# A change to a kernel

A Trainium2 kernel in Tile. Each change is traced through the code before it is run; then its result is given, and at the end why.

## The inputs

From the reference program:

~~~python
D_MODEL = 1024
BATCH = 1
SEQ = 512
DEPTH = 1
N_META = 16
BLOCK = 128
PAD = BLOCK - N_META
EPS = 1e-6
NEG = -1e30
SSD_INNER = 2 * D_MODEL
SSD_HEADDIM = 64
SSD_HEADS = SSD_INNER // SSD_HEADDIM
SSD_GROUPS = 4
SSD_HPG = SSD_HEADS // SSD_GROUPS
SSD_STATE = 128
SSD_CONV = 4
SSD_XBC = SSD_INNER + 2 * SSD_GROUPS * SSD_STATE
ATT_HEADS = 16
ATT_KV_HEADS = 2
ATT_HEADDIM = 64
ATT_GQ = ATT_HEADS // ATT_KV_HEADS
WINDOW = 128
ATT_Q = ATT_HEADS * ATT_HEADDIM
ATT_KV = ATT_KV_HEADS * ATT_HEADDIM
REL_BUCKETS = 32
REL_MAX_DIST = 128
D_FF = 2816
FFN_CONV = 3
N_BRANCH = 2
IN_WIDTHS = (SSD_INNER, SSD_XBC, SSD_HEADS, ATT_Q, ATT_KV, ATT_KV, D_MODEL, D_MODEL)
D_IN_PROJ = SSD_INNER + SSD_XBC + SSD_HEADS + ATT_Q + 2 * ATT_KV + N_BRANCH * D_MODEL
HG_HEADS = 8
HG_DIM = 128
HG_WIDTH = HG_HEADS * HG_DIM
HG_CHUNK = 32
MLA_HEADS = 8
QK_NOPE = 128
QK_ROPE = 64
QK_DIM = QK_NOPE + QK_ROPE
V_DIM = 128
Q_LORA = 3 * D_MODEL // 8
KV_LORA = D_MODEL // 4
Q_BLOCK = 128
def setup_inputs(seed=0):
    out = dict(first_inputs(seed))
    for name, value in second_inputs(seed + 1).items():
        if name != "x":
            out[name + "_2"] = value
    return out
def setup_inputs(seed=0):
    import zlib
    import numpy as np
    out = dict(_drawn_inputs(seed))
    spreads = {}
    factors = {'ssd_conv_b': 6.981,
     'attn_sinks': 8.0,
     'ffn_conv_b': 8.0,
     'norm_g_2': 5.985,
     'b_gate_2': 8.0,
     'lb_logits_2': 8.0,
     'hg_norm_g_2': 28.236,
     'q_a_g_2': 8.0,
     'kv_a_g_2': 8.0,
     'final_norm_g_2': 7.762}
    for name, (base, spread) in spreads.items():
        noise = np.random.default_rng([zlib.crc32(name.encode()), seed]).standard_normal(out[name].shape)
        drawn = base * np.exp(spread * noise) if base else spread * noise
        out[name] = __import__('jax').numpy.asarray(drawn.astype(out[name].dtype))
    for name, factor in factors.items():
        out[name] = (out[name] * factor).astype(out[name].dtype)
    return out
~~~

## The kernel

This version passes the check below. Parts that the changes do not touch are left out, as marked.

~~~python
import math
from contextlib import ExitStack
import numpy as np
import concourse.bacc as bacc
import concourse.bass as bass
import concourse.tile as tile
from concourse import mybir
from concourse._compat import with_exitstack
from concourse.bass_utils import run_bass_kernel_spmd
F32 = mybir.dt.float32
F32R = mybir.dt.float32r
BF16 = mybir.dt.bfloat16
I32 = mybir.dt.int32
U8 = mybir.dt.uint8
AF = mybir.ActivationFunctionType
ALU = mybir.AluOpType
AX = mybir.AxisListType
D = 1024
NT = 528
NO = 514
T0 = NT - NO
NX = 512
CH = 106
NCH = 5
NTP = CH * NCH
ROWS = 103
EPS = 1e-6
NEG = -1e30
NFF = 22
_PP = {}
# ... lines 31 to 38 left out
NPP = _n
_BP = {"dtb": NPP, "alog": NPP + 32, "sink": NPP + 64}
NBP = 80
class Ctx:
    pass
def split_hl(g, src, hi, lo, scale=None):
    nc = g.nc
    if scale is None:
        nc.scalar.activation(hi, src, AF.Copy)
        nc.vector.tensor_tensor(lo, src, hi.bitcast(F32), ALU.subtract)
    else:
        nc.scalar.activation(hi, src, AF.Copy, scale=scale)
        nc.vector.scalar_tensor_tensor(lo, src, scale, hi.bitcast(F32), ALU.mult, ALU.subtract)
def wload(g, src, nk=8, eng=None):
    nc = g.nc
    with g.tc.high_priority():
        raw = g.wp.tile([128, 1024], F32, name="wraw", tag="wraw", bufs=2)
        n = nk * 128
        nc.sync.dma_start(out=raw[:, :n], in_=src[:, :n])
        hi = g.wp.tile([128, 8, 128], F32R, name="whi", tag="whi", bufs=3)
        lo = g.wp.tile([128, 8, 128], F32R, name="wlo", tag="wlo", bufs=3)
        hf = hi.rearrange("p a b -> p (a b)")
        lf = lo.rearrange("p a b -> p (a b)")
# ... lines 62 to 64 left out
def gemm(g, ps, slots, rhs, c0, n):
    nc = g.nc
    last = len(slots) - 1
    for i, ((wh, wl), (uh, ul)) in enumerate(zip(slots, rhs)):
        a = uh[:, c0:c0 + n]
        b = ul[:, c0:c0 + n]
        nc.tensor.matmul(ps, wh, a, start=(i == 0), stop=False)
        nc.tensor.matmul(ps, wh, b, start=False, stop=False)
        nc.tensor.matmul(ps, wl, a, start=False, stop=(i == last))
def slots_of(units, sel=None):
    out = []
    for hi, lo in units:
        for k in range(8):
            out.append((hi[:, k, :], lo[:, k, :]))
    return out if sel is None else [out[i] for i in sel]
def rsqrt(g, x, p, n, scale, tag, eps=EPS):
    nc = g.nc
    ms = g.tiny.tile([128, 32], F32, name="rq_m", tag="rq_m", bufs=2)[:p, :n]
    u = g.tiny.tile([128, 32], F32, name="rq_u", tag="rq_u", bufs=2)[:p, :n]
    y = g.tiny.tile([128, 32], F32, name="rq_y", tag=f"rq_{tag}", bufs=2)[:p, :n]
    nc.vector.tensor_scalar(ms, x, scale, eps, ALU.mult, ALU.add)
    nc.vector.tensor_scalar(y.bitcast(I32), ms.bitcast(I32), -0.5, float(0x5F3759DF), ALU.mult, ALU.add)
    for _ in range(3):
        nc.vector.tensor_tensor(u, y, y, ALU.mult)
        nc.vector.scalar_tensor_tensor(u, u, -0.5, ms, ALU.mult, ALU.mult)
        nc.vector.scalar_tensor_tensor(y, u, 1.5, y, ALU.add, ALU.mult)
    return y
def psum(g, tag="t"):
    return g.pp.tile([128, 512], F32, name=f"ps_{tag}", tag=tag, bufs=g.psb[tag])
def bcast_rows(g, dst, y, rows, nchunk, ntok, fac=1.0, tag="t"):
    nc = g.nc
    per = 512 // rows
    for c0 in range(0, nchunk, per):
        c1 = min(nchunk, c0 + per)
        ps = psum(g, tag)
        for c in range(c0, c1):
            m = min(rows, ntok - c * rows)
            nc.tensor.matmul(ps[:, (c - c0) * rows:(c - c0) * rows + m], y[:m, c:c + 1].broadcast_to([m, 128]), g.ident[:m, :m], start=True, stop=True)
        e = min(ntok, c1 * rows)
        nc.scalar.activation(dst[:, c0 * rows:e], ps[:, :e - c0 * rows], AF.Copy, scale=fac)
class SumSq:
    def __init__(self, g, pool, rows, nchunk, ntok, tag="ssq", bufs=1, sqtag="sq", sqbufs=2):
        self.g, self.pool, self.rows, self.nchunk, self.ntok = g, pool, rows, nchunk, ntok
        self.tag, self.bufs, self.sqtag, self.sqbufs = tag, bufs, sqtag, sqbufs
        self.parts = []
    def add(self, src, scale=None):
# ... lines 111 to 116 left out
        tag, bufs = (self.sqtag, self.sqbufs) if self.parts else (self.tag, self.bufs)
        sq = self.pool.tile([128, w], F32, name="sq", tag=tag, bufs=bufs)
# ... lines 119 to 122 left out
    def sums(self, ptag="t"):
        nc = self.g.nc
        ps = psum(self.g, ptag)
        r = self.rows
        m = len(self.parts) - 1
        for i, t in enumerate(self.parts):
            for c in range(self.nchunk):
                nc.tensor.matmul(
                    ps[:r, c:c + 1], t[:, c * r:(c + 1) * r], self.g.ones[:, 0:1],
                    start=(i == 0 and c == 0), stop=(i == m and c == self.nchunk - 1))
        return ps[:r, :self.nchunk]
    def rstd(self, width, tag, ptag="t"):
        return rsqrt(self.g, self.sums(ptag), self.rows, self.nchunk, 1.0 / width, tag)
def pcol(g, name, i=0, n=1):
    return g.par[:, _PP[name] + i:_PP[name] + i + n]
def evac_mul(g, dst, ps_list, R, r0):
    o = 0
    for ps, n in ps_list:
        g.nc.vector.tensor_tensor(dst[:, o:o + n], ps[:, :n], R[:, r0 + o:r0 + o + n], ALU.mult)
        o += n
def proj(g, w, rhs, c0, halves, tag="g"):
    out = []
    sl = slots_of([w])[:len(rhs)]
    for n in halves:
        ps = psum(g, tag)
        gemm(g, ps[:, :n], sl, rhs, c0, n)
        out.append((ps, n))
        c0 += n
    return out
def scaled(g, pool, name, src, n, f):
    t = pool.tile([128, n], F32, name=name, tag=name)
    g.nc.vector.tensor_scalar(t, pcol(g, src, 0, n), f, None, ALU.mult)
    return t
H1 = (264, 264)
H2 = (258, 256)
def r3(t):
    return t.rearrange("p (c s) -> p c s", s=CH)
class Mixer:
    def __init__(self, g, mp):
        self.g, self.mp = g, mp
        self.nc = g.nc
        self.fills = []
    def fill(self, n):
        for _ in range(min(n, len(self.fills))):
            self.fills.pop(0)()
    def load(self):
        g, nc, mp = self.g, self.nc, self.mp
        self.R = mp.tile([128, NT], F32, name="R", tag="R")
        self.u = []
        with g.tc.tile_pool(name="ld", bufs=1, side="right", reuse_waits="tile") as lp:
            hs, acc = [], {}
            for k in range(8):
                h = lp.tile([128, NT], F32, name="h0", tag="h0", bufs=8)
# ... lines 176 to 180 left out
            for k, h in enumerate(hs):
                hi = mp.tile([128, NT], F32R, name=f"uh{k}", tag="uh", bufs=8)
                lo = mp.tile([128, NT], F32R, name=f"ul{k}", tag="ul", bufs=8)
# ... lines 184 to 186 left out
                sq = lp.tile([128, NT], F32, name="sq", tag=f"sq{k}")
# ... lines 188 to 203 left out
    def steps(self, wk, dp):
        g, nc = self.g, self.nc
        wd = [t.rearrange("p a b -> p (a b)") for t in self.w0]
        slots = [tuple(t[:, k * 32:k * 32 + 32] for t in wd) for k in range(8)]
        dtf = wk.tile([32, NTP], F32, name="dtf", tag="ec", bufs=2)
# ... lines 209 to 218 left out
        sm = lambda nm: wk.tile([128, NCH, 32], F32, name=nm, tag=nm, bufs=1)
# ... lines 220 to 240 left out
        ea = wk.tile([128, 32], F32, name="ea", tag="ea", bufs=1)
# ... lines 242 to 252 left out
        cst = wk.tile([32, NTP], F32, name="cst", tag="ec", bufs=2)
# ... lines 254 to 258 left out
        csd = dp.tile([32, NTP], F32, name="csd", tag="csd", bufs=1)
        nc.sync.dma_start(out=csd, in_=cst)
        self.dt, self.cs, self.dst, self.dec, self.csd = dt, cs, dst, dec, csd
    def conv_tile(self, wk, unit, ci, dest):
        g, nc = self.g, self.nc
        pl = proj(g, wload(g, g.a["w_in"][unit]), self.u, 0, H1)
        xr = wk.tile([128, 3 + NT], F32, name="xr", tag="xr", bufs=2)
        nc.gpsimd.memset(xr[:, 0:3], 0.0)
        evac_mul(g, xr[:, 3:], pl, self.R, 0)
        cv = wk.tile([128, NT], F32, name="cv", tag="cv", bufs=2)
# ... lines 269 to 275 left out
    def group_tiles(self, wk, gi):
        B = wk.tile([128, NTP], F32, name="B", tag="B", bufs=2)
        C = wk.tile([128, NTP], F32, name="C", tag="C", bufs=2)
        xs = [self.g.up.tile([128, NTP], F32, name="xs", tag="xs", bufs=8) for _ in range(4)]
        base = gi * 10
        jobs = [lambda: self.conv_tile(wk, base, 16 + gi, B), lambda: self.conv_tile(wk, base + 1, 20 + gi, C)]
        for i in range(4):
            jobs.append(lambda i=i: self.conv_tile(wk, base + 2 + i, gi * 4 + i, xs[i]))
        return (B, C, xs), jobs
    def group_start(self, wk, gi, tiles):
        g, nc = self.g, self.nc
        B, C, xs = tiles
        cbm = wk.tile([128, NTP], F32, name="cbm", tag="cbm", bufs=1)
# ... lines 289 to 297 left out
        bt = wk.tile([128, 4, 128], F32, name="bt", tag="bt", bufs=1)
# ... lines 299 to 303 left out
    def pair_a(self, wk, gi, i):
# ... lines 305 to 308 left out
        xd = wk.tile([128, NCH, 128], F32, name="xd", tag="xd", bufs=2)
# ... lines 310 to 318 left out
        xe = wk.tile([128, 4, 128], F32, name="xe", tag="xe", bufs=1)
# ... lines 320 to 323 left out
        for k in range(2):
            E = wk.tile([128, NTP], F32, name="E", tag="E", bufs=4)
# ... lines 326 to 332 left out
        ec = wk.tile([128, NTP], F32, name="ec", tag="ec", bufs=2)
# ... lines 334 to 339 left out
        S = wk.tile([128, 4, 128], F32, name="S", tag="S", bufs=2)
# ... lines 341 to 348 left out
    def pair_b(self, wk, gi, i, parts):
        g, nc = self.g, self.nc
        xd, Es, ec, S, C, x = parts
        pl = proj(g, wload(g, g.a["w_in"][gi * 10 + 6 + i]), self.u, T0, H2)
        z = wk.tile([128, NO], F32, name="z", tag="z", bufs=2)
        evac_mul(g, z, pl, self.R, T0)
        gt = wk.tile([128, NO], F32, name="gt", tag="gt", bufs=2)
# ... lines 356 to 361 left out
        y = wk.tile([128, NTP], F32, name="y", tag="y", bufs=1)
        dsk = pcol(g, "dskip", gi * 4 + i)
        for c0, c1 in ((0, 3), (3, 5)):
            yd = psum(g, "a")
            for c in range(c0, c1):
                for k in range(2):
                    nc.tensor.matmul(
                        yd[k * 64:k * 64 + 64, (c - c0) * CH:(c - c0 + 1) * CH], xd[:CH, c, k * 64:k * 64 + 64],
                        Es[k][:CH, c * CH:(c + 1) * CH], start=True, stop=True)
            cc = slice(c0 * CH, c1 * CH)
            nc.vector.scalar_tensor_tensor(y[:, cc], x[:, cc], dsk, yd[:, :(c1 - c0) * CH], ALU.mult, ALU.add)
        nc.gpsimd.tensor_tensor(y[:, CH:], y[:, CH:], ec[:, CH:], ALU.add)
# ... lines 374 to 378 left out
        hi = self.mp.tile([128, NO], F32R, name="yh", tag="yh", bufs=4)
        lo = self.mp.tile([128, NO], F32R, name="yl", tag="yl", bufs=4)
        split_hl(g, gt, hi, lo, pcol(g, "ssdn", gi * 4 + i))
        self.rhs.append((hi, lo))
    def group_end(self, wk, gi):
        g = self.g
        rg = self.ssq.rstd(2048.0, "g", "o")
        Rg = self.mp.tile([128, NO], F32, name="Rg", tag="Rg", bufs=2)
        bcast_rows(g, Rg, rg, ROWS, 5, NO, 0.5, "o")
        rhs = self.rhs
        return [lambda c2=c2: self.branch(wk, gi, c2, rhs, Rg) for c2 in range(4)]
    def branch(self, wk, gi, c2, rhs, Rg):
        g, nc = self.g, self.nc
        w = wload(g, g.a["w_ssd"][gi * 4 + c2])
        for k in range(2):
# ... lines 394 to 396 left out
            t = acc if gi == 0 else self.mp.tile([128, NO], F32, name="bt2", tag="bt2", bufs=2)
# ... lines 398 to 404 left out
    def kv_jobs(self):
        g, nc, mp = self.g, self.nc, self.mp
        base = 40
        self.kt = mp.tile([128, NT], F32, name="kt", tag="kt")
        self.vt = mp.tile([128, NT], F32, name="vt", tag="vt")
        self.qs = []
        def q(j):
            pl = proj(g, wload(g, g.a["w_in"][base + 2 + j]), self.u, T0, H2)
            t = g.up.tile([128, NTP], F32, name="q", tag="xs", bufs=8)
            o = 0
            for ps, n in pl:
                nc.vector.scalar_tensor_tensor(t[:, o:o + n], ps[:, :n], 0.125, self.R[:, T0 + o:T0 + o + n], ALU.mult, ALU.mult)
                o += n
            self.qs.append(t)
        return [
            lambda: evac_mul(g, self.kt, proj(g, wload(g, g.a["w_in"][base]), self.u, 0, H1), self.R, 0),
            lambda: evac_mul(g, self.vt, proj(g, wload(g, g.a["w_in"][base + 1]), self.u, 0, H1), self.R, 0),
        ] + [lambda j=j: q(j) for j in range(8)]
    def attention(self, wk, nfill):
        g, nc = self.g, self.nc
        kt, vt, qs = self.kt, self.vt, self.qs
        KO = (0, 144, 416, 688, 960)
        kx = wk.tile([128, 960], F32, name="kx", tag="kx")
        for b in range(4):
            t, n = (16, 128) if b == 0 else (16 + 128 * (b - 1), 256)
            nc.gpsimd.tensor_copy(kx[0:64, KO[b]:KO[b] + n], kt[0:64, t:t + n])
            nc.gpsimd.tensor_copy(kx[0:64, KO[b] + n:KO[b + 1]], kt[0:64, 0:16])
            if b:
                nc.gpsimd.tensor_copy(kx[64:128, KO[b]:KO[b] + 16], kt[64:128, 0:16])
                nc.gpsimd.tensor_copy(kx[64:128, KO[b] + 16:KO[b + 1]], kt[64:128, t:t + 256])
            else:
                nc.gpsimd.tensor_copy(kx[64:128, 0:144], kt[64:128, 0:144])
        half = (slice(0, 64), slice(64, 128))
        kh = [wk.tile([128, 960], F32R, name=f"kh{k}", tag=f"kh{k}") for k in range(2)]
        kl = wk.tile([128, 960], F32R, name="kl", tag="kl")
        for k in range(2):
            r = half[k]
            nc.scalar.activation(kh[k][r, :], kx[r, :], AF.Copy)
            nc.vector.tensor_tensor(kl[r, :], kx[r, :], kh[k][r, :].bitcast(F32), ALU.subtract)
            nc.vector.tensor_copy(kh[k][half[1 - k], :], kh[k][r, :].bitcast(F32))
        kbd = wk.tile([128, 32], F32, name="kbd", tag="kbd")
        nc.gpsimd.memset(kbd, 0.0)
        nc.gpsimd.tensor_copy(kbd[0:64, 0:16], kt[0:64, 0:16])
        nc.gpsimd.tensor_copy(kbd[64:128, 16:32], kt[64:128, 0:16])
        vtok = wk.tile([128, 4, 128], F32, name="vtok", tag="vtok")
        px = psum(g)
        for b in range(4):
            nc.tensor.transpose(px[:, b * 128:(b + 1) * 128], vt[:, 16 + b * 128:144 + b * 128], g.ident)
        nc.scalar.activation(vtok.rearrange("p a b -> p (a b)"), px, AF.Copy)
        vbd = wk.tile([128, 32], F32, name="vbd", tag="vbd")
        nc.gpsimd.memset(vbd, 0.0)
        nc.gpsimd.tensor_copy(vbd[0:64, 0:16], vt[0:64, 0:16])
        nc.gpsimd.tensor_copy(vbd[64:128, 16:32], vt[64:128, 0:16])
        vm = wk.tile([32, 128], F32, name="vm", tag="vm")
        px = psum(g)
        nc.tensor.transpose(px[:32, :128], vbd, g.ident)
        nc.scalar.activation(vm, px[:32, :128], AF.Copy)
        sink = g.par[:, _BP["sink"]:_BP["sink"] + 16]
        hb = wk.tile([2, 256], F32, name="hb", tag="hb")
        nc.sync.dma_start(out=hb, in_=g.a["bias_h"])
        ph = psum(g)
        for j in range(8):
            nc.tensor.matmul(ph[:2, j * 32:(j + 1) * 32], qs[j][:, 0:2], kbd, start=True, stop=True)
        sh = wk.tile([2, 256], F32, name="sh", tag="sh")
        nc.vector.tensor_tensor(sh, ph[:2, :256], hb, ALU.add)
        sh3 = sh.rearrange("p (h k) -> p h k", k=16)
        t1 = lambda nm: wk.tile([2, 16], F32, name=nm, tag=nm)
        mh, eh, rh = t1("mh"), t1("eh"), t1("rh")
        nc.vector.tensor_reduce(mh, sh3, axis=AX.X, op=ALU.max)
        nc.vector.tensor_tensor(mh, mh, sink[:2], ALU.max)
        nc.vector.tensor_tensor(sh3, sh3, mh.unsqueeze(2).broadcast_to([2, 16, 16]), ALU.subtract)
        nc.vector.tensor_tensor(eh, sink[:2], mh, ALU.subtract)
        nc.scalar.activation(sh, sh, AF.Exp)
        nc.scalar.activation(eh, eh, AF.Exp)
# ... lines 479 to 485 left out
        pth = wk.tile([32, 16], F32, name="pth", tag="pth")
        nc.vector.tensor_copy(pth, ph[:32, :16])
        ph = psum(g)
        for j in range(8):
            nc.tensor.matmul(ph[:, j * 2:j * 2 + 2], vm, pth[:, j * 2:j * 2 + 2], start=True, stop=True)
        halo = wk.tile([128, 16], F32, name="halo", tag="halo")
        nc.vector.tensor_copy(halo, ph[:, :16])
        def scores(j):
            q = qs[j]
            bias = wk.tile([128, 2, 272], F32, name="bias", tag="bias", bufs=2)
            bias0 = wk.tile([128, 2, 144], F32, name="bias0", tag="bias0", bufs=2)
            nc.sync.dma_start(out=bias, in_=g.a["bias"][j])
            nc.sync.dma_start(out=bias0, in_=g.a["bias0"][j])
            s = wk.tile([128, 4, 544], F32, name="s", tag="s", bufs=2)
            mx = wk.tile([128, 4, 2], F32, name="mx", tag="mx", bufs=2)
            sm = wk.tile([128, 4, 2], F32, name="sm", tag="sm", bufs=2)
            es = wk.tile([128, 4, 2], F32, name="es", tag="es", bufs=2)
            qx = []
            for k in range(2):
                t = wk.tile([128, 512], F32R, name="qx", tag=f"qx{k}", bufs=2)
                r = half[k]
                nc.scalar.activation(t[r, :], q[r, 2:NO], AF.Copy)
                nc.vector.tensor_tensor(t[half[1 - k], :], q[r, 2:NO], t[r, :].bitcast(F32), ALU.subtract)
                qx.append(t)
            lay = lambda b, k: (s[:, b, k * 272:(k + 1) * 272] if b else s[:, 0, k * 144:(k + 1) * 144])
            for b in range(4):
                for k in range(2):
                    n = 272 if b else 144
                    keys, cols = slice(KO[b], KO[b + 1]), slice(b * 128, (b + 1) * 128)
                    ps = psum(g, "a")
                    nc.tensor.matmul(ps[:, :n], qx[k][:, cols], kh[k][:, keys], start=True, stop=False)
                    nc.tensor.matmul(ps[:, :n], qx[k][half[k], cols], kl[half[k], keys], start=False, stop=True)
                    nc.vector.tensor_tensor_reduce(
                        out=lay(b, k), in0=ps[:, :n], in1=(bias if b else bias0)[:, k, :], scale=1.0,
                        scalar=sink[:, 2 * j + k:2 * j + k + 1], op0=ALU.add, op1=ALU.max, accum_out=mx[:, b, k:k + 1])
            snk = sink[:, 2 * j:2 * j + 2].unsqueeze(1).broadcast_to([128, 4, 2])
            nc.vector.tensor_tensor(es, snk, mx, ALU.subtract)
            nc.vector.tensor_scalar(mx, mx, -1.0, None, ALU.mult)
            for b in range(4):
# ... lines 525 to 533 left out
        def values(j, s):
            q = qs[j]
            ptm = wk.tile([32, 512], F32, name="ptm", tag="ptm", bufs=2)
            pm = psum(g)
            for b in range(4):
                m0 = 256 if b else 128
                nc.tensor.transpose(pm[:32, b * 128:(b + 1) * 128], s[:, b, m0:m0 + 32], g.ident)
            nc.vector.tensor_copy(ptm, pm[:32, :])
            pv = psum(g, "o")
            for b in range(4):
                pt = wk.tile([128, 2, 2, 128], F32, name="pt", tag="pt", bufs=3)
                ptf = pt.rearrange("p a b c -> p (a b c)")
                px = psum(g)
                if b:
                    for k in range(2):
                        for t in range(2):
                            c0 = k * 288 + t * 128
                            nc.tensor.transpose(px[:, (k * 2 + t) * 128:(k * 2 + t + 1) * 128], s[:, b, c0:c0 + 128], g.ident)
                    nc.scalar.activation(ptf, px, AF.Copy)
                else:
                    for k in range(2):
                        nc.tensor.transpose(px[:, k * 128:(k + 1) * 128], s[:, 0, k * 160:k * 160 + 128], g.ident)
                    nc.scalar.activation(pt[:, :, 1, :], px[:, :256].rearrange("p (a c) -> p a c", a=2), AF.Copy)
                cols = slice(b * 128, (b + 1) * 128)
                nc.tensor.matmul(pv[:, cols], vm, ptm[:, cols], start=(b == 0), stop=False)
                for k in range(2):
                    rows = slice(k * 64, k * 64 + 64)
                    if b:
                        nc.tensor.matmul(pv[rows, cols], vtok[:, b - 1, rows], pt[:, k, 0, :], start=False, stop=False)
                    nc.tensor.matmul(pv[rows, cols], vtok[:, b, rows], pt[:, k, 1, :], start=False, stop=(b == 3))
            nc.scalar.activation(q[:, 2:NO], pv, AF.Copy)
            nc.vector.tensor_copy(q[:, 0:2], halo[:, 2 * j:2 * j + 2])
        prev = scores(0)
        for j in range(8):
            nxt = scores(j + 1) if j < 7 else None
            values(j, prev)
            prev = nxt
            self.fill(nfill[j])
    def gate_tile(self, pool, s, ct, bufs, tag):
        g, nc = self.g, self.nc
        pl = proj(g, wload(g, g.a["w_in"][50 + 8 * s + ct]), self.u, T0, H2)
        t = pool.tile([128, NO], F32, name="gate", tag=tag, bufs=bufs)
        evac_mul(g, t, pl, self.R, T0)
        nc.scalar.activation(t, t, AF.Tanh, scale=0.5, bias=g.gb[:, 8 * s + ct:8 * s + ct + 1])
        return t
    def gate_jobs(self):
        g, nc = self.g, self.nc
        self.ga = []
        def ssd(ct):
            t = self.gate_tile(self.mp, 0, ct, 2, "bt2")
            nc.vector.scalar_tensor_tensor(self.acc[ct], t, 1.0, self.acc[ct], ALU.add, ALU.mult)
        def att(ct):
            tag, bufs = ("gx", 3) if ct < 3 else (("yh", "yl")[ct % 2], 4)
            self.ga.append(self.gate_tile(self.mp, 1, ct, bufs, tag))
        return [lambda ct=ct: ssd(ct) for ct in range(8)], [lambda ct=ct: att(ct) for ct in range(8)]
def first_mixer(g, h1):
    nc, tc = g.nc, g.tc
    with ExitStack() as ctx:
        mp = ctx.enter_context(tc.tile_pool(name="mix", bufs=1, side="left", reuse_waits="tile"))
        m = Mixer(g, mp)
        m.load()
        m.acc = [g.up.tile([128, NO], F32, name=f"acc{i}", tag="acc", bufs=8) for i in range(8)]
        with tc.tile_pool(name="ssd", bufs=1, side="right", reuse_waits="tile") as wk, \
                tc.tile_pool(name="ssdd", bufs=1, space=bass.MemoryType.DRAM) as dp:
# ... lines 598 to 602 left out
            for gi in range(4):
                if gi < 3:
                    nxt, jobs = m.group_tiles(wk, gi + 1)
                else:
                    nxt, jobs = None, m.kv_jobs()
                m.group_start(wk, gi, tiles)
# ... lines 609 to 625 left out
        with tc.tile_pool(name="att", bufs=1, side="right", reuse_waits="tile") as wk:
# ... lines 627 to 629 left out
        g.hp = g.ctx.enter_context(tc.tile_pool(name="h1", bufs=1, side="right", reuse_waits="tile"))
        h1 += [g.hp.tile([128, NO], F32, name=f"h1_{i}", tag=f"h1_{i}") for i in range(8)]
        with tc.tile_pool(name="atb", bufs=1, side="right", reuse_waits="tile") as hp:
            hl = []
            for j in range(8):
                hi = hp.tile([128, NO], F32R, name=f"ah{j}", tag=f"ah{j}")
                lo = hp.tile([128, NO], F32R, name=f"al{j}", tag=f"al{j}")
# ... lines 637 to 639 left out
            for ct in range(8):
# ... lines 641 to 648 left out
                hi = mp.tile([128, NT], F32R, name="mh", tag="uh", bufs=8)
                lo = mp.tile([128, NT], F32R, name="ml", tag="ul", bufs=8)
# ... lines 651 to 660 left out
def ffn(g, h1):
    nc, tc = g.nc, g.tc
    with ExitStack() as ctx:
        up = g.up
        ap = ctx.enter_context(tc.tile_pool(name="ffa", bufs=1, side="left", reuse_waits="tile"))
        wk = ctx.enter_context(tc.tile_pool(name="ffw", bufs=1, side="right", reuse_waits="tile"))
        R = up.tile([128, NO], F32, name="R2", tag="R")
        ssq = SumSq(g, wk, ROWS, 5, NO)
        u = []
        for k in range(8):
            hi = up.tile([128, NO], F32R, name=f"fh{k}", tag="xs", bufs=8)
            lo = up.tile([128, NO], F32R, name=f"fl{k}", tag="acc", bufs=8)
# ... lines 673 to 677 left out
        for f in range(NFF):
            cv = []
            for s in range(2):
                ci = s * NFF + f
                pl = proj(g, wload(g, g.a["w_ffn_in"][2 * f + s]), u, 0, H2)
                x = wk.tile([128, NO], F32, name="fx", tag="x", bufs=4)
                evac_mul(g, x, pl, R, 0)
                c = wk.tile([128, NX], F32, name="fc", tag="c", bufs=4)
# ... lines 686 to 692 left out
            hi = ap.tile([128, NX], F32R, name=f"aH{f}", tag=f"aH{f}")
            lo = ap.tile([128, NX], F32R, name=f"aL{f}", tag=f"aL{f}")
# ... lines 695 to 709 left out
def norm512(g, y, dst, fac=1.0):
    bcast_rows(g, dst, y, 128, 4, NX, fac)
class Block2:
    SIZES = {
        "y": 14, "lf": 8, "kk": 8, "ki": 2, "ko": 2, "v": 2, "q": 2, "kt": 2, "z": 2, "S": 2, "o": 2,
    }
    def __init__(self, g, h2):
        self.g, self.nc, self.h2 = g, g.nc, h2
    def t(self, tag, shape=(128, NX), dt=F32, name=None):
        return self.wk.tile(list(shape), dt, name=name or tag, tag=tag, bufs=self.SIZES.get(tag, 1))
    def proj(self, w, rhs, tag="g"):
        (ps, _), = proj(self.g, w, rhs, 0, (NX,), tag)
        return ps
    def win(self, i, tag="g"):
        return self.proj(wload(self.g, self.g.a["w_in2"][i]), self.u, tag)
    def mulR(self, dst, ps, R, fac=1.0):
        if fac == 1.0:
            self.nc.vector.tensor_tensor(dst, ps, R, ALU.mult)
        else:
            self.nc.vector.scalar_tensor_tensor(dst, ps, fac, R, ALU.mult, ALU.mult)
    def norms(self, pool):
# ... lines 731 to 734 left out
        for k in range(8):
            x = h2[k][:, 2:]
            hi = g.up.tile([128, NX], F32R, name=f"vh{k}", tag="xs", bufs=8)
            lo = g.up.tile([128, NX], F32R, name=f"vl{k}", tag="acc", bufs=8)
# ... lines 739 to 743 left out
        m = g.tiny.tile([128, 4], F32, name="m12", tag="m12")
# ... lines 745 to 748 left out
        self.R = g.up.tile([128, NX], F32, name="R3", tag="R")
        norm512(g, r12, self.R)
        return r1, r12
    def block_input(self, k):
        x = self.h2[k][:, 2:]
        self.nc.vector.scalar_tensor_tensor(x, x, pcol(self.g, "nfin", k), self.R1, ALU.mult, ALU.mult)
# ... lines 755 to 778 left out
    def hgrn_a(self, h):
# ... lines 780 to 783 left out
        ki = self.t("ki")
        nc.scalar.activation(ki, b, AF.Exp, scale=-1.0)
# ... lines 786 to 792 left out
        dec = self.wk.tile([128, 4, 4], F32, name="dec2", tag="dec2", bufs=2)
        nc.scalar.activation(dec.rearrange("p a b -> p (a b)"), b3[:, :, 31], AF.Exp)
        pd = self.wk.tile([128, 4, 5], F32, name="pd", tag="pd", bufs=2)
# ... lines 796 to 798 left out
        vf = self.t("vf")
# ... lines 800 to 824 left out
        A = self.at[h % 2]
# ... lines 826 to 834 left out
    def silu2(self, z):
        th = self.t("th")
        self.nc.scalar.activation(th, z, AF.Tanh)
        self.nc.vector.scalar_tensor_tensor(z, th, 1.0, z, ALU.add, ALU.mult)
    def hgrn_b(self, h, parts):
# ... lines 840 to 845 left out
        for c in range(3):
            nc.tensor.matmul(px[:, c * 128:(c + 1) * 128], kt[:, c, :], v[:, c, :], start=True, stop=True)
        S = self.t("S", (128, 3, 128))
        nc.vector.tensor_copy(S[:, 0, :], px[:, 0:128])
# ... lines 850 to 852 left out
        for c in range(4):
            nc.tensor.matmul(po[:, c * 128:(c + 1) * 128], A[:, c, :], v[:, c, :], start=(c == 0), stop=False)
        for c in range(1, 4):
            s = slice(c * 128, (c + 1) * 128)
            nc.tensor.matmul(po[:, s], q[:, s], S[:, c - 1, :], start=False, stop=(c == 3))
        o = self.t("o")
        ss = self.wk.tile([128, 4], F32, name="ss", tag="ss", bufs=2)
        for c in range(4):
            s = slice(c * 128, (c + 1) * 128)
            nc.scalar.activation(o[:, s], po[:, s], AF.Square, accum_out=ss[:, c:c + 1])
        r = rsqrt(g, ss, 128, 4, 1.0 / 128.0, "o")
        for c in range(4):
            s = slice(c * 128, (c + 1) * 128)
            nc.scalar.activation(o[:, s], po[:, s], AF.Copy, scale=r[:, c:c + 1])
        px = psum(g)
        for c in range(4):
            s = slice(c * 128, (c + 1) * 128)
            nc.tensor.transpose(px[:, s], o[:, s], g.ident)
        y = self.t("y")
        nc.vector.scalar_tensor_tensor(y, px, pcol(g, "hgg"), z, ALU.mult, ALU.mult)
        self.ya.append(y)
    def lora_jobs(self):
# ... lines 875 to 877 left out
        def part(name, first, i, n, gname):
            if i == 0:
                self.lat[name] = []
                self.ss = SumSq(g, self.wk, 128, 4, NX, "ssqa", 1, "ssqb", 1)
            t = self.t("lt")
            self.mulR(t, self.win(first + i), self.R)
            hi = self.t("lf", dt=F32R)
            lo = self.t("kk", dt=F32R)
            split_hl(g, t, hi, lo, pcol(g, gname, i))
            self.ss.add(t)
            self.lat[name].append((hi, lo))
            if i == n - 1:
                self.rl[name] = self.ss.rstd(128.0 * n, gname)
        def kpe():
            self.cosT, self.sinT = self.t("kk"), self.t("kk")
            nc.sync.dma_start(out=self.cosT, in_=g.a["cosT"])
            nc.sync.dma_start(out=self.sinT, in_=g.a["sinT"])
            k = self.t("lf")
            self.mulR(k, self.win(base + 2), self.R)
            self.rope(k)
            self.kpe = (self.t("R1", dt=F32R, name="kph"), self.t("lt", dt=F32R, name="kpl"))
            split_hl(g, k, *self.kpe)
            self.qx = self.t("kk", dt=F32R, name="qx")
        def norm(name):
            r = self.t("lf")
            norm512(g, self.rl[name], r)
            self.rl[name] = (self.rl[name], r)
        def gate(h):
            z = self.t("y" if h < 6 else "z")
            self.mulR(z, self.win(base + 6 + h), self.R, 0.5)
            self.silu2(z)
            self.mz[h] = z
        j = [lambda i=i: part("kv", base, i, 2, "kvag") for i in range(2)]
        j += [lambda i=i: part("q", base + 3, i, 3, "qag") for i in range(3)]
        self.gate = gate
        return j, kpe, norm
    def rope(self, x):
        g, nc = self.g, self.nc
        t = self.t("th")
        for i in range(4):
            nc.sync.dma_start(out=t[32 * i:32 * i + 32, :], in_=x[32 * (i ^ 1):32 * (i ^ 1) + 32, :])
        nc.vector.tensor_tensor(t, t, self.sinT, ALU.mult)
        nc.gpsimd.tensor_tensor(x, x, self.cosT, ALU.mult)
        nc.vector.tensor_tensor(x, x, t, ALU.add)
    def mla_v(self):
# ... lines 923 to 927 left out
        for h in range(2):
            wh, wl = (t.rearrange("p a b -> p (a b)") for t in ws[h])
            for c in range(4):
                ps = psum(g, "g")
                for i in range(2):
                    k = slice(i * 512, (i + 1) * 512)
                    xh = kv[i][0][:, c * 128:(c + 1) * 128]
                    xl = kv[i][1][:, c * 128:(c + 1) * 128]
                    nc.tensor.matmul(ps, xh, wh[:, k], start=(i == 0), stop=False)
                    nc.tensor.matmul(ps, xl, wh[:, k], start=False, stop=False)
                    nc.tensor.matmul(ps, xh, wl[:, k], start=False, stop=(i == 1))
                nc.scalar.activation(self.vt[c * 2 + h], ps, AF.Copy, scale=rk[:, c:c + 1])
    def mla_a(self, h):
        g, nc = self.g, self.nc
# ... lines 942 to 946 left out
        ps = psum(g, "g")
        gemm(g, ps, slots_of([self.wuk])[(h % 4) * 2:(h % 4) * 2 + 2], kv, 0, 512)
        self.mulR(kn, ps, Rk)
        if h % 2 == 0:
            wq = [wload(g, g.a["w_uq"][(h // 2) * 2], eng=nc.gpsimd), wload(g, g.a["w_uq"][(h // 2) * 2 + 1], 1)]
            self.ql = slots_of(wq)
            self.qpe = self.t("vf")
            ps = psum(g, "g")
            gemm(g, ps, self.ql[6:9], qa, 0, 512)
            self.mulR(self.qpe, ps, Rq)
            self.rope(self.qpe)
        qn = self.t("ko")
        ps = psum(g, "g")
# ... lines 960 to 962 left out
    def mla_split(self, h, kn, qn):
        g, nc = self.g, self.nc
        kn2 = (self.t("kh", dt=F32R), self.t("kl", dt=F32R))
        qn2 = (self.t("qh", dt=F32R), self.t("ql", dt=F32R))
        split_hl(g, kn, *kn2)
        split_hl(g, qn, *qn2)
        qx, qpe = self.qx, self.qpe
        pr = slice((h % 2) * 64, (h % 2) * 64 + 64)
        pl = slice(64 - (h % 2) * 64, 128 - (h % 2) * 64)
        nc.scalar.activation(qx[pr, :], qpe[pr, :], AF.Copy)
        nc.vector.tensor_tensor(qx[pl, :], qpe[pr, :], qx[pr, :].bitcast(F32), ALU.subtract)
        return kn2, qn2
    def mla_b(self, h, parts):
        g, nc = self.g, self.nc
        kn2, qn2 = parts
        qx, (kph, kpl) = self.qx, self.kpe
        pr = slice((h % 2) * 64, (h % 2) * 64 + 64)
        scale = 192.0 ** -0.5
        p23 = self.t("rst", (128, 3, 128), name="p23")
        pT = [self.t(f"at{h % 2}", (128, 4, 128), name="pT"), self.t("S", (128, 3, 128), name="pT1"), p23[:, 0:2, :], p23[:, 2:3, :]]
        mx = self.wk.tile([128, 4], F32, name="mx2", tag="ss", bufs=2)
        sm = self.wk.tile([128, 4], F32, name="sm2", tag="sm2", bufs=2)
        def soft(b):
            n = (b + 1) * 128
            qs = slice(b * 128, (b + 1) * 128)
            ps = psum(g, "a")
            nc.tensor.matmul(ps[:, :n], qn2[0][:, qs], kn2[0][:, :n], start=True, stop=False)
            nc.tensor.matmul(ps[:, :n], qn2[1][:, qs], kn2[0][:, :n], start=False, stop=False)
            nc.tensor.matmul(ps[:, :n], qn2[0][:, qs], kn2[1][:, :n], start=False, stop=False)
            nc.tensor.matmul(ps[:, :n], qx[:, qs], kph[:, :n], start=False, stop=False)
            nc.tensor.matmul(ps[:, :n], qx[pr, qs], kpl[pr, :n], start=False, stop=False)
            nc.tensor.matmul(ps[:, b * 128:n], g.identb, g.amask, start=False, stop=True)
            nc.vector.tensor_reduce(mx[:, b:b + 1], ps[:, :n], axis=AX.X, op=ALU.max)
            nc.vector.tensor_scalar(mx[:, b:b + 1], mx[:, b:b + 1], -scale, None, ALU.mult)
            p = self.t("o", name="p")
            nc.scalar.activation(p[:, :n], ps[:, :n], AF.Exp, scale=scale, bias=mx[:, b:b + 1], accum_out=sm[:, b:b + 1])
            nc.vector.reciprocal(sm[:, b:b + 1], sm[:, b:b + 1])
            nc.vector.tensor_scalar(p[:, :n], p[:, :n], sm[:, b:b + 1], None, ALU.mult)
            return p
        def flip(b, p):
            px = psum(g)
            for j in range(b + 1):
                nc.tensor.transpose(px[:, j * 128:(j + 1) * 128], p[:, j * 128:(j + 1) * 128], g.ident)
            for j in range(b + 1):
                nc.scalar.activation(pT[j][:, b - j, :], px[:, j * 128:(j + 1) * 128], AF.Copy)
        prev = soft(3)
        for b in (2, 1, 0):
            nxt = soft(b)
            flip(b + 1, prev)
            prev = nxt
        flip(0, prev)
        return pT
    def mla_c(self, h, pT):
        g, nc = self.g, self.nc
        if h not in self.mz:
            self.gate(h)
        z = self.mz[h]
        po = psum(g, "o")
        for j in range(4):
            nc.tensor.matmul(
                po[:, j * 128:], self.vt[2 * j + h // 4][:, (h % 4) * 128:(h % 4) * 128 + 128],
                pT[j].rearrange("p a b -> p (a b)"), start=(j == 0), stop=(j == 3))
        nc.vector.tensor_tensor(z, po, z, ALU.mult)
    def run(self, r1, r12):
        self.forgets()
        self.R1 = self.t("R1")
        norm512(self.g, r1, self.R1)
        self.ya = []
        jobs, kpe, norm = self.lora_jobs()
        prev = self.hgrn_a(0)
        for h in range(8):
            nxt = self.hgrn_a(h + 1) if h < 7 else None
            if h == 7:
                norm("kv")
                norm("q")
                kpe()
            self.hgrn_b(h, prev)
            prev = nxt
            for k in ((h,) if h < 6 else (6, 7) if h == 6 else ()):
                self.block_input(k)
            if 1 <= h < 6:
# ... lines 1044 to 1054 left out
    def output(self):
# ... lines 1056 to 1083 left out
        HN = NX // 2
        ssq = [SumSq(g, self.wk, 128, 2, HN, f"at{i}", 1, ("o", "ki")[i]) for i in range(2)]
        x = [t[:, 2:] for t in h2]
        def add(ct, ps, c0, n):
            c = slice(c0, c0 + n)
            nc.vector.tensor_tensor(x[ct][:, c], ps[:, :n], x[ct][:, c], ALU.add)
            for i in range(2):
                if c0 <= i * HN < c0 + n:
                    ssq[i].add(x[ct][:, i * HN:(i + 1) * HN])
        for ct in range(6):
            add(ct, self.proj(wload(g, g.a["w_out2"][ct]), merged), 0, NX)
        ws = [wload(g, g.a["w_out2"][ct]) for ct in (6, 7)]
        def half(ct, i):
            (ps, _), = proj(g, ws[ct - 6], merged, i * HN, (HN,))
            add(ct, ps, i * HN, HN)
# ... lines 1099 to 1121 left out
def second_consts(g, cp):
    nc = g.nc
    g.identb = cp.tile([128, 128], BF16, name="identb", tag="identb")
    nc.vector.tensor_copy(g.identb, g.ident)
    g.amask = cp.tile([128, 128], BF16, name="amask", tag="amask")
    nc.vector.tensor_tensor(g.amask, g.tri, g.ident, ALU.subtract)
    nc.vector.tensor_scalar(g.amask, g.amask, NEG, None, ALU.mult)
    g.cmask = cp.tile([128, 128], U8, name="cmask", tag="cmask")
    nc.vector.tensor_copy(g.cmask, g.tri)
    g.bg2 = scaled(g, cp, "bg2", "bg2", 16, 0.5)
    g.wfg = cp.tile([128, 8], F32, name="wfg", tag="wfg")
    nc.vector.tensor_tensor(g.wfg, pcol(g, "nfin", 0, 8), pcol(g, "ng2", 0, 8), ALU.mult)
    g.lb = cp.tile([128, 8], F32, name="lbt", tag="lbt")
    g.lb1 = cp.tile([128, 8], F32, name="lb1", tag="lb1")
    l0, l1 = pcol(g, "lb", 0, 8), pcol(g, "lb", 8, 8)
    e = cp.tile([128, 16], F32, name="lbe", tag="lbe")
# ... lines 1138 to 1145 left out
def second_block(g, h2):
    b = Block2(g, h2)
    with g.tc.tile_pool(name="b2c", bufs=1, side="right", reuse_waits="tile") as cp:
        second_consts(g, cp)
        with g.tc.tile_pool(name="b2n", bufs=1, side="right", reuse_waits="tile") as pool:
            r1, r12 = b.norms(pool)
        with g.tc.tile_pool(name="b2", bufs=1, side="right", reuse_waits="tile") as pool:
            b.wk = pool
            b.run(r1, r12)
@with_exitstack
def two_hybrid_blocks(ctx, tc, aps):
# ... lines 1157 to 1159 left out
    cp = ctx.enter_context(tc.tile_pool(name="const", bufs=1, side="left"))
    g.tiny = ctx.enter_context(tc.tile_pool(name="tiny", bufs=1, side="left"))
    g.wp = ctx.enter_context(tc.tile_pool(name="wts", bufs=1, side="left"))
    pctx = ctx.enter_context(ExitStack())
    g.pp = pctx.enter_context(tc.tile_pool(name="ps", bufs=1, space=bass.MemoryType.PSUM, reuse_waits="tile"))
    g.psb = {"g": 3, "a": 2, "t": 2, "o": 1}
    def const(name, n, q):
        t = cp.tile([128, n], F32, name=name, tag=name)
        q.dma_start(out=t, in_=aps[name])
        return t
    g.up = ctx.enter_context(tc.tile_pool(name="u", bufs=1, side="left", reuse_waits="tile"))
# ... lines 1171 to 1174 left out
    g.ones = cp.tile([128, 128], F32, name="ones", tag="ones")
# ... lines 1176 to 1180 left out
    g.pp = pctx.enter_context(tc.tile_pool(name="ps2", bufs=1, space=bass.MemoryType.PSUM, reuse_waits="tile"))
    g.psb = {"g": 2, "a": 3, "t": 2, "o": 1}
    second_block(g, h1)
def _tiles(w, cols=None):
    if cols is not None:
        w = w[:, cols]
    K, N = w.shape
    return np.ascontiguousarray(w.reshape(K // 128, 128, N // 128, 128).transpose(2, 1, 0, 3).reshape(N // 128, 128, K))
def _chan(v):
    return v.reshape(-1, 128).T
def _t5_bucket(dist):
    d = np.maximum(dist, 0)
    big = 16 + (np.log(np.maximum(d, 16).astype(np.float32) / np.float32(16)) / np.float32(math.log(8.0)) * np.float32(16)).astype(np.int32)
    return np.where(d < 16, d, np.minimum(big, 31))
def layout(inputs):
    I = {k: np.asarray(v) for k, v in inputs.items()}
# ... lines 1197 to 1203 left out
    cols = []
# ... lines 1205 to 1224 left out
    cols = [ar(1024, 2048)]
# ... lines 1226 to 1235 left out
    for pr in range(4):
# ... lines 1237 to 1247 left out
    P = np.zeros((128, NPP + NBP), f)
    def put(name, a):
        P[:, _PP[name]:_PP[name] + a.shape[1]] = a
# ... lines 1251 to 1274 left out
    def tab(dist, ok):
        t = rb[_t5_bucket(dist)]
        return np.where(ok[:, :, None], t, f(NEG)).transpose(2, 0, 1)
# ... lines 1278 to 1302 left out
def kernel(**inputs):
    nc = bacc.Bacc("TRN2", target_bir_lowering=False, num_devices=1)
    arrays, aps = {}, {}
    for name, a in layout(inputs).items():
        arrays[f"in_{name}"] = a
        aps[name] = nc.dram_tensor(f"in_{name}", a.shape, mybir.dt.from_np(a.dtype), kind="ExternalInput").ap()
    aps["out"] = nc.dram_tensor("out_0", (8, 128, NX), F32, kind="ExternalOutput").ap()
    with tile.TileContext(nc, schedule_with_timeline_sim=True) as tc:
        two_hybrid_blocks(tc, aps)
    r = run_bass_kernel_spmd(nc, [arrays], core_ids=[0])
    y = r.results[0]["out_0"]
    return np.ascontiguousarray(y.reshape(D, NX).T).reshape(1, NX, D)
~~~

## The check

Each version is built for the chip and then run in the instruction-level simulator with its race detector on. The run must end, and the outputs must be finite and agree with the reference within bounds. A version can fail by a data race, a semaphore race, a deadlock, NaN or inf, wrong values, a read of memory that it has not written, or a refusal by the build. The simulator fills memory that was never written with NaN and refuses most reads of bytes that still belong to an earlier tile. Tile gives a tile its slot at its first write; tiles of one tag take their slots in the order in which the code first writes them, while other ready work may be reordered; a deadlock over slots is found when the kernel is built.

## Change 1, to the kernel above

~~~diff
--- before.py
+++ after.py
@@ -424,7 +424,7 @@
         g, nc = self.g, self.nc
         kt, vt, qs = self.kt, self.vt, self.qs
         KO = (0, 144, 416, 688, 960)
-        kx = wk.tile([128, 960], F32, name="kx", tag="kx")
+        kx = wk.tile([128, 960], F32, name="kx", tag="s", bufs=2)
         for b in range(4):
             t, n = (16, 128) if b == 0 else (16 + 128 * (b - 1), 256)
             nc.gpsimd.tensor_copy(kx[0:64, KO[b]:KO[b] + n], kt[0:64, t:t + n])
@@ -436,12 +436,13 @@
                 nc.gpsimd.tensor_copy(kx[64:128, 0:144], kt[64:128, 0:144])
         half = (slice(0, 64), slice(64, 128))
         kh = [wk.tile([128, 960], F32R, name=f"kh{k}", tag=f"kh{k}") for k in range(2)]
-        kl = wk.tile([128, 960], F32R, name="kl", tag="kl")
+        kl = [wk.tile([128, 960], F32R, name=f"kl{k}", tag=f"kl{k}") for k in range(2)]
         for k in range(2):
-            r = half[k]
+            r, z = half[k], half[1 - k]
+            nc.gpsimd.memset(kl[k][z, :].bitcast(F32), 0.0)
             nc.scalar.activation(kh[k][r, :], kx[r, :], AF.Copy)
-            nc.vector.tensor_tensor(kl[r, :], kx[r, :], kh[k][r, :].bitcast(F32), ALU.subtract)
-            nc.vector.tensor_copy(kh[k][half[1 - k], :], kh[k][r, :].bitcast(F32))
+            nc.vector.tensor_tensor(kl[k][r, :], kx[r, :], kh[k][r, :].bitcast(F32), ALU.subtract)
+            nc.vector.tensor_copy(kh[k][z, :], kh[k][r, :].bitcast(F32))
         kbd = wk.tile([128, 32], F32, name="kbd", tag="kbd")
         nc.gpsimd.memset(kbd, 0.0)
         nc.gpsimd.tensor_copy(kbd[0:64, 0:16], kt[0:64, 0:16])
@@ -514,7 +515,7 @@
                     keys, cols = slice(KO[b], KO[b + 1]), slice(b * 128, (b + 1) * 128)
                     ps = psum(g, "a")
                     nc.tensor.matmul(ps[:, :n], qx[k][:, cols], kh[k][:, keys], start=True, stop=False)
-                    nc.tensor.matmul(ps[:, :n], qx[k][half[k], cols], kl[half[k], keys], start=False, stop=True)
+                    nc.tensor.matmul(ps[:, :n], qx[k][:, cols], kl[k][:, keys], start=False, stop=True)
                     nc.vector.tensor_tensor_reduce(
                         out=lay(b, k), in0=ps[:, :n], in1=(bias if b else bias0)[:, k, :], scale=1.0,
                         scalar=sink[:, 2 * j + k:2 * j + k + 1], op0=ALU.add, op1=ALU.max, accum_out=mx[:, b, k:k + 1])
@@ -540,6 +541,7 @@
                 nc.tensor.transpose(pm[:32, b * 128:(b + 1) * 128], s[:, b, m0:m0 + 32], g.ident)
             nc.vector.tensor_copy(ptm, pm[:32, :])
             pv = psum(g, "o")
+            nc.tensor.matmul(pv, vm, ptm, start=True, stop=False)
             for b in range(4):
                 pt = wk.tile([128, 2, 2, 128], F32, name="pt", tag="pt", bufs=3)
                 ptf = pt.rearrange("p a b c -> p (a b c)")
@@ -555,7 +557,6 @@
                         nc.tensor.transpose(px[:, k * 128:(k + 1) * 128], s[:, 0, k * 160:k * 160 + 128], g.ident)
                     nc.scalar.activation(pt[:, :, 1, :], px[:, :256].rearrange("p (a c) -> p a c", a=2), AF.Copy)
                 cols = slice(b * 128, (b + 1) * 128)
-                nc.tensor.matmul(pv[:, cols], vm, ptm[:, cols], start=(b == 0), stop=False)
                 for k in range(2):
                     rows = slice(k * 64, k * 64 + 64)
                     if b:
@@ -895,8 +896,14 @@
             k = self.t("lf")
             self.mulR(k, self.win(base + 2), self.R)
             self.rope(k)
-            self.kpe = (self.t("R1", dt=F32R, name="kph"), self.t("lt", dt=F32R, name="kpl"))
-            split_hl(g, k, *self.kpe)
+            kph = self.t("R1", dt=F32R, name="kph")
+            nc.scalar.activation(kph, k, AF.Copy)
+            kpl = [self.t(n, dt=F32R, name="kpl") for n in ("lt", "lf")]
+            for i in range(2):
+                r, z = slice(i * 64, i * 64 + 64), slice(64 - i * 64, 128 - i * 64)
+                nc.gpsimd.memset(kpl[i][z, :].bitcast(F32), 0.0)
+                nc.vector.tensor_tensor(kpl[i][r, :], k[r, :], kph[r, :].bitcast(F32), ALU.subtract)
+            self.kpe = (kph, kpl)
             self.qx = self.t("kk", dt=F32R, name="qx")
         def norm(name):
             r = self.t("lf")
@@ -976,7 +983,6 @@
         g, nc = self.g, self.nc
         kn2, qn2 = parts
         qx, (kph, kpl) = self.qx, self.kpe
-        pr = slice((h % 2) * 64, (h % 2) * 64 + 64)
         scale = 192.0 ** -0.5
         p23 = self.t("rst", (128, 3, 128), name="p23")
         pT = [self.t(f"at{h % 2}", (128, 4, 128), name="pT"), self.t("S", (128, 3, 128), name="pT1"), p23[:, 0:2, :], p23[:, 2:3, :]]
@@ -990,7 +996,7 @@
             nc.tensor.matmul(ps[:, :n], qn2[1][:, qs], kn2[0][:, :n], start=False, stop=False)
             nc.tensor.matmul(ps[:, :n], qn2[0][:, qs], kn2[1][:, :n], start=False, stop=False)
             nc.tensor.matmul(ps[:, :n], qx[:, qs], kph[:, :n], start=False, stop=False)
-            nc.tensor.matmul(ps[:, :n], qx[pr, qs], kpl[pr, :n], start=False, stop=False)
+            nc.tensor.matmul(ps[:, :n], qx[:, qs], kpl[h % 2][:, :n], start=False, stop=False)
             nc.tensor.matmul(ps[:, b * 128:n], g.identb, g.amask, start=False, stop=True)
             nc.vector.tensor_reduce(mx[:, b:b + 1], ps[:, :n], axis=AX.X, op=ALU.max)
             nc.vector.tensor_scalar(mx[:, b:b + 1], mx[:, b:b + 1], -scale, None, ALU.mult)
~~~

### Trace

1. The diff, hunk by hunk.
 - `attention`: `kx` moves from tag `kx` to tag `s`, bufs=2, shared with the score tile `s`.
 - `attention`: `kl` becomes two tiles, `kl0` and `kl1`, each [128, 960] F32R. Half `z` is memset on GpSimd and half `r` gets the residual. The duplicate of `kh` uses `z`.
 - `scores`: the second matmul contracts 128 partitions with `kl[k]`.
 - `values`: one matmul of `vm` with all of `ptm` opens `pv`; the four per-block matmuls go.
 - `kpe`: `split_hl` is unrolled; `kpl` becomes two tiles with tags `lt` and `lf`, each half zero.
 - `mla_b`: `pr` goes; the residual matmul uses `qx[:, qs]` and `kpl[h % 2][:, :n]`.

2. `kx` in tag `s`. A slot is sized to the largest tile: `s` is 4*544*4 = 8704 bytes per partition and `kx` is 960*4 = 3840, so it fits. First writes in order are `kx`, then `s` of j=0, then j=1. The j=0 tile takes the second slot. Does j=1 wait on something that needs j=1? `kx` is read only by the `kh` activations and the `kl` subtractions, and both come before `scores(0)`. It is released with no dependence on a score tile. Space: tag `kx` goes (3840) and one `kl` tile is added (3840), net zero.

3. `kl` contents. For k=0, `z` is rows 64:128, memset to 0.0, and `r` is rows 0:64, the residual. For k=1 the halves swap. All 128 partitions of both tiles are written for all 960 columns. `qx[k]` holds the high part of q in `half[k]` and the low part in the other half; the low part now meets zeros, so the term stays q_hi times k_lo. Both are finite. The operands start at partition 0, and the duplicate into `kh` has the same operands as before, `z` being `half[1 - k]`.

4. The memset through `.bitcast(F32)`. GpSimd writes SBUF, which is legal for it, and zero has the same value in either format. Whether the builder objects to an F32R matmul operand written in part through an F32 view is not shown by the printed lines, and the Trainium skill does not say. This stays a small open risk for a build refusal.

5. `pv`. `vm` is [32, 128] and `ptm` is [32, 512], so the output is 128 by 512 fp32, one 2 KiB bank. The Trainium skill's PSUM page says that a matmul with `first_mm` clears the bits over the bank in the quadrants it writes; here that is all four quadrants, and it also sets every column. The later matmuls on `pv[rows, cols]` have start=False and add. Is there a block whose base term was lost? b=0..3 cover columns 0:512, and so does the new matmul. `ptm` is fully written by `nc.vector.tensor_copy(ptm, pm[:32, :])` before it. The sum is unchanged.

6. `mla_b` arithmetic. For h even, `qx[0:64]` is the high part and `qx[64:128]` the low part; `kpl[0]` has the residual in rows 0:64 and zeros below. For h odd, `kpl[1]` mirrors it. So q_hi times k_lo is kept. `pr` is still defined inside `mla_split`, its remaining user, and no printed line of `mla_b` after the change uses it.

7. The tags of `kpl`. `SIZES` gives `"lf": 8`; `lt` has no entry, so it has one slot. `kpl[0]` takes `lt` after the five `part` temporaries, whose readers (`split_hl`, `ss.add`) are finished earlier in code order. That is the slot the old `kpl` had.

8. The `lf` slots, counted. `part` makes `hi = self.t("lf", dt=F32R)` once per job; `j` has 2 "kv" jobs and 3 "q" jobs, so 5 tiles, kept in `self.lat`. `norm("kv")` and `norm("q")` each make `r = self.t("lf")`, kept in `self.rl`: 7. `kpe` makes `k = self.t("lf")`: 8. The new `kpl[1]` is the ninth. The companion tag `kk` checks the count: 5 low parts, `cosT`, `sinT` and `qx` make 8 of its 8. Before the change `lf` was exactly full at 8 too.

9. Can any of the eight be released before `kpl[1]` is first written? Any earlier users of the tag, in lines left out, can only hold slots, not add any, so they are set aside.
 - `kv` high parts: `gemm(g, ps, slots_of([self.wuk])..., kv, 0, 512)` is in `mla_a` for every head, and `mla_v` reads `kv[i][0]`.
 - `q` high parts: `gemm(g, ps, self.ql[6:9], qa, 0, 512)` at h = 0, 2, 4, 6.
 - The two norm tiles: `self.mulR(kn, ps, Rk)` for every head and `self.mulR(self.qpe, ps, Rq)` for every even head. The lines binding `kv`, `qa`, `Rk` and `Rq` are left out, but the names match what `self.lat` and `self.rl` keep.
 - `k`: read by the subtraction for i=0 and by the one for i=1, `tensor_tensor(kpl[1][r, :], k[r, :], ...)`.

10. The loop at i=1. The first write of `kpl[1]` is the memset of rows 0:64, and it needs an `lf` slot. The subtraction writing `kpl[1][64:128]` also reads `k`, so `k` is released only after it; it comes after `kpl[1]` has a slot. `k` therefore cannot give the slot.

11. Could the scheduler run MLA work ahead and free a `kv`, `q` or norm tile? Those tiles are last used at h=6 or h=7. `mla_split` writes `kh`, `kl`, `qh` and `ql`, one slot each, with tiles first written in code order. The tiles of head 0 are read by the `soft` matmuls of `mla_b(0)`, whose accumulation ends only after the matmul on `kpl`. For even heads that reads `kpl[0]`, which can be complete, so head 0 may go through. Head 1's `mla_b` reads `kpl[1]`, and head 2's `mla_split` waits for head 1's `kh` tiles to be released. `kn` and `qn` have few slots (`ko` has 2), so `mla_a` stops a few heads in, far short of h=6. No `lf` tile is released.

12. The wait is thus a cycle: `kpl[1]` waits for a slot; `k` waits for the subtraction into `kpl[1]`; the other seven wait for later heads, which wait for `kpl[1]`. The old code split `k` into `R1` and `lt` and needed no ninth tile.

13. Weighing. Attention's changes close: `kx` sharing, zero halves and the `pv` opening keep their values. The memset view remains a slight doubt over a build refusal. The `lf` cycle holds on every schedule, since no release is independent of `kpl[1]`, and such a cycle over slots is found when the kernel is built. The forecast is a deadlock.

Verdict before the run: it deadlocks (chance of passing: 5 in 100).

### Result

The version deadlocked.

~~~text
DeadlockException: Deadlock detected!
Tile kpl_15124 (needed by I-15127, InstMemset from kernel.py::904) is waiting for a slot of tag 'lf' of pool 'b2' (bufs=8); all of that tag's slots are held by lf_13745, lf_13991, lf_14260, lf_14506, lf_14752, lf_15062, lf_15069, lf_15080.
Tile ps_a_15633 (needed by I-15634, InstMatmult from kernel.py::995) is waiting for a slot of tag 'a' of pool 'ps2' (bufs=3); all of that tag's slots are held by ps_a_15578, ps_a_15591, ps_a_15613.
Tile kh_15660 (needed by I-15664, InstActivation from kernel.py::47) is waiting for a slot of tag 'kh' (without tag= or offset=, a tile's tag is its name) of pool 'b2' (bufs=1); all of that tag's slots are held by kh_15510.
Tile qh_15662 (needed by I-15666, InstActivation from kernel.py::47) is waiting for a slot of tag 'qh' (without tag= or offset=, a tile's tag is its name) of pool 'b2' (bufs=1); all of that tag's slots are held by qh_15512.
Tile ps_g_15836 (needed by I-15837, InstMatmult from kernel.py::71) is waiting for a slot of tag 'g' of pool 'ps2' (bufs=2); all of that tag's slots are held by ps_g_15795, ps_g_15816.
Tile ki_15794 (needed by I-15802, InstTensorTensor from kernel.py::728) is waiting for a slot of tag 'ki' (without tag= or offset=, a tile's tag is its name) of pool 'b2' (bufs=2); all of that tag's slots are held by ki_15520, ki_15670.
Tile vf_15815 (needed by I-15826, InstTensorTensor from kernel.py::728) is waiting for a slot of tag 'vf' (without tag= or offset=, a tile's tag is its name) of pool 'b2' (bufs=1); all of that tag's slots are held by vf_15541.
Tile whi_16085 (needed by I-16087, InstActivation from kernel.py::62) is waiting for a slot of tag 'whi' (without tag= or offset=, a tile's tag is its name) of pool 'wts' (bufs=3); all of that tag's slots are held by whi_15790, whi_15805, whi_15931.
[cut]
~~~

## Trying a fix

Steps 8 to 12 found it: kpl_15124, the F32R tile whose InstMemset at line 904 waits, is the ninth live tile of tag 'lf' (bufs=8), and lf_15080 is `k`. A repair must take `k` out of 'lf'; tag 'o', with two short-lived slots, suits.

~~~diff
--- before.py
+++ after.py
@@ -894,5 +894,5 @@
             nc.sync.dma_start(out=self.cosT, in_=g.a["cosT"])
             nc.sync.dma_start(out=self.sinT, in_=g.a["sinT"])
-            k = self.t("lf")
+            k = self.t("o")
             self.mulR(k, self.win(base + 2), self.R)
             self.rope(k)
~~~

Tag 'lf' then holds seven kept tiles plus `kpl[1]`, eight in all. In 'o', `k` stands between the tiles of heads 6 and 7 of `hgrn_b`; neither release needs the other, and size and space stay equal. `kpl[1]` keeps its 'lf' slot longer than `k` did, so a left-out later user could wait. The message was cut, and the F32 memset of an F32R operand stays a small doubt. Passing is likely. Chance of passing: 85 in 100.

The patched version passed the check.

The pass bears out the forecast: with `k` in tag `o`, `kpl[1]` gets its `lf` slot and no later user of that tag deadlocks. The patch cures the fault for the check and keeps every part of the change; in the printed lines, `k` now shares two slots with `o` of `hgrn_b`, `p` of `mla_b` and the `sq` tiles of one `SumSq` in `output`. The sentence that a repair must take `k` out of `lf` was too strong: a tag with a free slot for `kpl[1]`, or a ninth `lf` slot if SBUF had room, would also break this cycle. That no left-out line uses `o` in a conflicting way was a guess, which the pass supports. The patched version was not run on a chip.

## Why change 1 failed

The deciding rule is that a tile gets its slot at its first write, and a slot comes free only after the last use of the tile that holds it. The build's message shows the rule at work; the count comes from the code. Before the change `split_hl` wrote only to `R1` and `lt`, so the release of `k` needed no further `lf` slot.

On a chip. The build stops while the instructions are being ordered, so no program exists and nothing reaches a chip.

The trace in hindsight. Steps 8, 10 and 12 decided it, and they hold: nine `lf` tiles against eight slots, with `k` tied to the ninth. Step 9's claims about `kv`, `qa`, `Rk` and `Rq`, and step 11's about how far heads run ahead, rested partly on left-out lines; the eight holders and the waits on `kh`, `qh` and `ki` agree with them. The doubt in step 4 over `.bitcast(F32)` memsets is settled for the build by the patched version, which keeps them on both `kl` tiles and both `kpl` tiles.

To carry over. When a change adds a tile to a shared tag, count the tiles of that tag alive at its first write against its slots. If none is free, check that some holder's last use can come without the new tile, be the dependence direct, as in an instruction that reads the holder and writes the new tile, or through other tiles and their slots.
